# A change to a kernel

A Trainium2 kernel in raw Bass for eight cores. Each change is traced through the code before it is run; then its result is given, and at the end why.

## The inputs

From the reference program:

~~~python
D_MODEL = 1024
BATCH = 8
SEQ = 2048
DEPTH = 4
DEC_BATCH = 128
DEC_SEQ = 4
PAST_LEN = 16384
PAGE_SIZE = 128
N_MIXERS = 4
D_FF = 2816
FFN_HALF = 0.5
EPS = 1e-6
CONV_A_WIDTH = 31
CONV_B_WIDTH = 3
GMLP_WIDTH = D_MODEL
CHUNK = 128
C_HEADS = 8
C_HEAD_DIM = GMLP_WIDTH // C_HEADS
POOL_WINDOWS = (2, 4, 8, 16)
POOL_GROUPS = len(POOL_WINDOWS)
POOL_GROUP_DIM = D_MODEL // POOL_GROUPS
POOL_PAD = max(POOL_WINDOWS) - 1
kernel_name = "hybrid_conv_gmlp_pool_decoder_step"
def setup_inputs(seed: int = 0) -> dict:
    key = jax.random.key(seed)
    ks = jax.random.split(key, 26)
    def nrm(k, shape, scale):
        return jax.random.normal(k, shape, jnp.float32) * scale
    D = D_MODEL
    return {
        "x_prompt": nrm(ks[0], (BATCH, SEQ, D), 1.0),
        "x_sample": nrm(ks[1], (DEC_BATCH, DEC_SEQ, D), 1.0),
        "state_conv_a": nrm(ks[2], (DEC_BATCH, CONV_A_WIDTH - 1, D), 0.5),
        "state_conv_b": nrm(ks[3], (DEC_BATCH, CONV_B_WIDTH - 1, D), 0.5),
        "state_pool": nrm(ks[4], (DEC_BATCH, POOL_PAD, D), 1.0),
        "norm_g": 1.0 + nrm(ks[5], (DEPTH, 6, D), 0.05),
        "ffn_w_in": nrm(ks[6], (DEPTH, 2, D, 2 * D_FF), D ** -0.5),
        "ffn_w_down": nrm(ks[7], (DEPTH, 2, D_FF, D), D_FF ** -0.5),
        "a_w_in": nrm(ks[8], (D, 2 * D), D ** -0.5),
        "a_conv_w": nrm(ks[9], (CONV_A_WIDTH, D), CONV_A_WIDTH ** -0.5),
        "a_conv_b": nrm(ks[10], (D,), 0.02),
        "a_ln_g": 1.0 + nrm(ks[11], (D,), 0.05),
        "a_ln_b": nrm(ks[12], (D,), 0.02),
        "a_w_out": nrm(ks[13], (D, D), D ** -0.5),
        "b_w_in": nrm(ks[14], (D, 3 * D), D ** -0.5),
        "b_conv_w": nrm(ks[15], (CONV_B_WIDTH, D), CONV_B_WIDTH ** -0.5),
        "b_w_out": nrm(ks[16], (D, D), D ** -0.5),
        "c_w_in": nrm(ks[17], (D, 2 * GMLP_WIDTH), D ** -0.5),
        "c_ln_g": 1.0 + nrm(ks[18], (GMLP_WIDTH,), 0.05),
        "c_ln_b": nrm(ks[19], (GMLP_WIDTH,), 0.02),
        "c_ws": nrm(ks[20], (C_HEADS, CHUNK, CHUNK), CHUNK ** -0.5),
        "c_bs": 1.0 + nrm(ks[21], (C_HEADS, CHUNK), 0.1),
        "c_w_out": nrm(ks[22], (GMLP_WIDTH, D), GMLP_WIDTH ** -0.5),
        "d_w_group": nrm(ks[23], (POOL_GROUPS, POOL_GROUP_DIM, POOL_GROUP_DIM), POOL_GROUP_DIM ** -0.5),
        "d_scale": 1.0 + nrm(ks[24], (D,), 0.1),
    }
~~~

## The kernel

This version passes the check below. Parts that the changes do not touch are left out, as marked.

~~~python
import contextlib
import heapq
import numpy as np
import concourse.bass as bass
import concourse.mybir as mybir
from concourse.bass_utils import run_bass_kernel_spmd
F32 = mybir.dt.float32
BF16 = mybir.dt.bfloat16
AF = mybir.ActivationFunctionType
ALU = mybir.AluOpType
NCORES = 8
D = 1024
# ... lines 13 to 24 left out
CT = 256
# ... lines 26 to 28 left out
STAGES = [('F', 0, 0), ('M', 0, 0), ('F', 0, 1), ('F', 1, 0), ('M', 1, 0), ('F', 1, 1),
          ('F', 2, 0), ('M', 2, 0), ('F', 2, 1), ('F', 3, 0), ('F', 3, 1)]
NSTG = len(STAGES)
# ... lines 32 to 37 left out
class Eng:
# ... lines 39 to 43 left out
    def wait_ge(self, sem, v):
        if self.e is None or self.seen.get(id(sem), 0) >= v:
            return
        self.seen[id(sem)] = v
        self.e.wait_ge(sem, v)
# ... lines 49 to 76 left out
class Sig:
# ... lines 78 to 81 left out
        self.at = {}
    def up(self, key, by=1):
        self.n += by
        self.at[key] = self.n
        return self.sem, by
    def of(self, key, strict=True):
        assert not strict or key in self.at, (self.name, key)
        return self.sem, (self.at[key] if strict else self.at.get(key, 1))
# ... lines 90 to 93 left out
        self.P = 64 if self.split else 128
# ... lines 95 to 98 left out
class Cols:
    def __init__(self, idx, off, npr, ns, toks):
        self.idx, self.off, self.npr, self.ns, self.toks = idx, off, npr, ns, toks
        self.n = npr + ns
        self.sl = slice(off, off + self.n)
def group_tiles(g):
    toks = list(range(8)) + ([8] if g == 0 else [])
    mix = [Cols(0, 0, 384, 0, [0, 1, 2]), Cols(1, 384, 384, 0, [3, 4, 5]), Cols(2, 768, 256, NS if g == 0 else 0, [t for t in toks if t > 5])]
    ffn = mix if g == 0 else [Cols(0, 0, 512, 0, [0, 1, 2, 3]), Cols(1, 512, 512, 0, [4, 5, 6, 7])]
    return toks, mix, ffn
def build_plan():
    plan = []
    srcs = []
    def cast(key, spec):
        plan.append((key, 'cast', len(srcs)))
        srcs.append(spec)
    for i, (kind, l, s) in enumerate(STAGES):
        if kind == 'M' and l == 0:
            for q in range(4):
                cast(('ai', q, 0), ('in', 'a_w_in', q * 256))
                cast(('ai', q, 1), ('in', 'a_w_in', D + q * 256))
            for j in range(2):
                for key in (('W', 2 * j), ('W', 2 * j + 1), ('C', j), ('F', j)):
                    plan.append((key, 'lent', None))
            for j in range(2, 4):
                plan.append((('F', j), 'lent', None))
            for kb in range(4):
                cast(('ao', kb), ('row', 'a_w_out', kb))
        elif kind == 'M' and l == 1:
            for q in range(4):
                for part in (2, 1, 0):
                    cast(('bi', q, part), ('in', 'b_w_in', part * D + q * 256))
# ... lines 131 to 140 stand in the diff
            for q in range(NQ):
                if i == KD and q == 8:
                    for j in range(2):
                        plan.append((('sp32', j), 'raw', ('sp', j)))
                    for j in range(2):
                        plan.append((('sphl', j), 'lent', None))
                cast(('fi', i, q, 0), ('ffi', l, s, q * 256))
                cast(('fi', i, q, 1), ('ffi', l, s, DFF + q * 256))
            if i == KD:
                for j in range(2):
                    plan.append((('dw32', j), 'raw', ('dw', j)))
                plan.append((('ds', 0), 'raw', ('ds', 0)))
                plan.append((('dwb', 0), 'lent', None))
            for kb in range(NQ):
                cast(('fd', i, kb), ('ffd', l, s, kb))
                if i == KD and kb == 5:
                    plan.append((('lo', 0), 'lent', None))
                    plan.append((('hi', 0), 'lent', None))
                    plan.append((('gpm', 0), 'raw', ('g', 3 * 6 + 3)))
                    plan.append((('gpf', 0), 'raw', ('g', 3 * 6 + 4)))
# ... lines 161 to 163 left out
        self.big, self.nbytes, self.top = big, nbytes, 0
    def at(self, off, shape, dt):
        n = int(np.prod(shape))
        nb = n * (4 if dt == F32 else 2)
        assert off % 4 == 0 and nb % 4 == 0 and off + nb <= self.nbytes, ("SBUF", off, nb, self.nbytes)
        v = self.big[:, off // 4:(off + nb) // 4]
        if dt != F32:
            v = v.bitcast(dt)
        names = "abcde"[:len(shape)]
        if len(shape) > 1:
            v = v.rearrange("p (%s) -> p %s" % (" ".join(names), " ".join(names)), **{names[i]: shape[i] for i in range(len(shape) - 1)})
        return v
# ... lines 176 to 184 left out
class Order:
    def __init__(self):
        self.heap = []
        self.n = 0
    def add(self, task, at=None):
        t = next(task, None) if at is None else at
        if t is not None:
            self.n += 1
            heapq.heappush(self.heap, (t, self.n, task))
    def upto(self, t):
        while self.heap and self.heap[0][0] <= t:
            due, n, task = heapq.heappop(self.heap)
            self.add(task)
    def play(self):
        self.upto(1e18)
def build_program():
# ... lines 201 to 204 left out
        return nc.dram_tensor(name, shape, F32, kind="ExternalInput").ap()
    def dout(name, shape):
        return nc.dram_tensor(name, shape, F32, kind="ExternalOutput").ap()
# ... lines 208 to 232 left out
    with contextlib.ExitStack() as st:
# ... lines 234 to 239 left out
        big = st.enter_context(nc.sbuf_tensor("big", [128, SB_BYTES // 4], F32))
# ... lines 241 to 312 left out
        SLOT, PREV, DUE, REL, LDV = {}, {}, {}, {}, {}
        HOLDS = []
        pet, BK, COL, BUF, XNS = {}, {}, {}, {}, {}
        ORD = {}
        strict = [False]
        def at(s, key):
            return sig(s).of(key, strict[0])
        def up(s, key, by=1):
# ... lines 321 to 325 left out
        def slot_at(key, shape, dt=BF16, off=0):
            return A.at(ring0 + SLOT.get(key, 0) * SLOT_BYTES + off, shape, dt)
        def loaded(key):
            return sig(land_sig(key)).of(key, strict[0])
        def land_sig(key):
            return RAW[key[1]] if key[1] in RAW else 'ld%d' % SLOT.get(key, 0)
        def prev(key):
            return [at(*x) for x in PREV.get(key, ())]
# ... lines 334 to 337 left out
        def via(k, t):
            i = k % NSTG
            kind, l, s = STAGES[i]
            if t == 8:
                return 'pe'
            if kind == 'M' and l == 0:
                return 'pe'
            if kind == 'M' and l == 2:
                return 'pe' if t < 3 else 'dma'
            if kind == 'M':
                return 'dma'
            return 'pe' if t >= 7 else 'dma'
        def kseq(k, t):
            return sum(len(groups[x // NSTG][0]) for x in range(k)) + groups[k // NSTG][0].index(t)
        C_SQ, C_RS, C_H, C_SQ2, C_RS2, C_X, C_T, C_XN = 0.2, 1.6, 2.8, 4.1, 5.5, 6.7, 8.2, 8.9
        def silu_time(k, ct, c):
            return pet[('ln', k, ct)] + 0.2 + (2.6 if ct != 's' else 0.9) * (1 + c // 4) + 0.5 * (c % 4)
        XR_ITEMS = {}
# ... lines 356 to 377 stand in the diff
            def bank(key, free_by, n=1):
                if n == 2 and P.ptr % 2:
                    P.ptr = (P.ptr + 1) % 8
                b = P.ptr
                P.ptr = (P.ptr + n) % 8
                for i in range(n):
                    for x in P.own[b + i]:
                        e.wait_ge(*at(*x))
                    P.own[b + i] = free_by
# ... lines 387 to 390 left out
            def xn_wait(k, toks):
                for t in toks:
                    while (k, t) not in XNS:
                        due, n, task = heapq.heappop(P.bg.heap)
                        P.t = max(P.t, due)
                        P.bg.add(task)
                    s, T = XNS[(k, t)]
                    P.t = max(P.t, T)
                    e.wait_ge(*at(s, (k, t)))
            def chan_group(out, wv, c0, nt):
                for kc in range(8):
                    m = e.matmul(out, lhsT=wv[:, kc, c0:c0 + 128], rhs=xn[:, kc, nt.sl], start=(kc == 0), stop=(kc == 7))
                P.t += 8 * cost(nt.n)
# ... lines 404 to 410 stand in the diff
                out = bk(b).bitcast(BF16)
                for c in range(tk.w // 128):
# ... lines 413 to 416 left out
                XNS[(k, t)] = ('ac_xn', P.t + 1.5)
            def chain_out(k, t, T, last=False):
# ... lines 419 to 425 stand in the diff
                else:
                    XNS[(k2, t)] = ('tr%d' % (kseq(k2, t) % 3), Tx + 4.5)
# ... lines 428 to 430 left out
            def ffn_in(k):
# ... lines 432 to 435 left out
                for q, n in in_order(k, nts, lead):
                    nt = nts[n]
                    if i == KD and g == 0 and (q, n) == (NQ - 1, 0):
                        P.bg.add(past_sums(g))
                    for j in (2 * q, 2 * q + 1):
                        P.bg.upto(P.t)
                        xn_wait(k, nt.toks)
                        for part, s in ((0, 'pe_gate'), (1, 'pe_up')):
# ... lines 444 to 449 left out
                            REL[key] = (P.t, [(s, (k, n, j))])
                        ORD[k].append((n, j))
            def tok_tile(k, t, lhs, keys, ready, last):
                tk = TOK[t]
                P.bg.upto(P.t)
# ... lines 455 to 457 left out
                for kb, key in enumerate(keys):
                    ready(kb)
                    e.wait_ge(*loaded(key))
                    wv = slot_at(key, [2, D])
                    for kc in (2 * kb, 2 * kb + 1):
# ... lines 463 to 466 left out
                    if kb == len(keys) - 1:
                        m.then_inc(*up('pe_tok', (k, t)))
                        mark(('tok', k, t))
                    elif last:
                        m.then_inc(*up('pe_wd', key))
                    if last:
                        REL[key] = (P.t, [('pe_tok', (k, t))] if kb == len(keys) - 1 else [('pe_wd', key)])
            def ffn_down(k):
                g, i = divmod(k, NSTG)
                toks, _, nts = groups[g]
                keys = [(g, 'fd', i, kb) for kb in range(NQ)]
# ... lines 478 to 484 stand in the diff
                for t in toks[:-1] if final else toks:
                    n = next(x.idx for x in nts if t in x.toks)
                    def ready(kb):
                        for j in (2 * kb, 2 * kb + 1):
                            e.wait_ge(*at('dv_g', (k, n, j)))
                    tok_tile(k, t, lambda kc, tk: gb[:, kc, tk.sl], keys, ready, t == toks[-1])
                    if i == KD:
                        P.bg.add(pool_mixer(k, t, P.t))
                    else:
# ... lines 494 to 499 stand in the diff
                P.bg.upto(P.t)
                b = bank(('tok', k, t), [], 2)
                for hf in range(2):
                    for kb, key in enumerate(keys):
                        for j in (2 * kb, 2 * kb + 1):
# ... lines 505 to 507 left out
                        for kc in (2 * kb, 2 * kb + 1):
# ... lines 509 to 512 left out
                for key in keys:
                    REL[key] = (P.t, [])
            def mixer_a(k):
                g = k // NSTG
# ... lines 517 to 524 stand in the diff
                            key = (g, 'ai', c // 2, part)
                            b = bank((s, k, nt.idx, c), [('ac_sg', (k, nt.idx, c)) if part else ('dv_glu', (k, nt.idx, c))])
                            e.wait_ge(*loaded(key))
                            m = chan_group(bk(b)[:, 0:nt.n], slot_at(key, [8, 256]), (c % 2) * 128, nt)
                            m.then_inc(*up(s, (k, nt.idx, c)))
                            mark((s, k, nt.idx, c))
                            REL[key] = (P.t, [(s, (k, nt.idx, c))])
                        ORD[k].append((nt.idx, c))
                def conv(i):
                    ct, hf, si = items[i]
                    x = i % NXB[g]
                    n = CT if ct != 's' else NS
                    for c in item_cs(items[i]):
                        P.bg.upto(P.t)
                        b = bank(('cv', k, ct, c), [('ac_cv', (k, ct, c)), ('dv_cv', (k, ct, c))])
                        e.wait_ge(*at('xr%d' % x, (k, i)))
                        if ct != 's':
                            e.wait_ge(*at('dv_xr', (k, i)))
                        e.wait_ge(*at('dv_W', (k, c // 2)))
                        wv = slot_at((g, 'W', c // 2), [64, 32])
                        for r in range(8):
                            for q in range(4):
                                if ct == 's':
                                    rhs = xrs[x][:, q, c % 2, r * 64:r * 64 + 64]
                                else:
                                    rhs = xr[x][:, q, c % 4, 4 * r:4 * r + CT]
                                m = e.matmul(bk(b)[32 * q:32 * q + 32, 0:n], lhsT=wv[:, (c % 2) * 32 + r * 4 + q, :], rhs=rhs, start=(r == 0), stop=(r == 7))
                        P.t += 8 * (n / 2400.0 + 0.0145)
                        m.then_inc(*up('pe_cv', (k, ct, c)))
                        mark(('cv', k, ct, c))
                        mark(('cvi', k, i))
                    for w in range(4):
                        REL[(g, 'W', w)] = (P.t, [('pe_cv', (k, ct, c))])
                    if ct != 's' or si % 2 == 1:
                        P.bg.add(stats(ct, hf), P.t + 2.2)
                def stats(ct, hf):
                    nb = 2 if ct != 's' else 1
                    Pn = 128 if ct != 's' else NS
                    ch = half_no(ct, hf)
                    cbv = slot_at((g, 'C', ch % 2), [4, CT if ct != 's' else NS])
# ... lines 565 to 573 left out
                    m.then_inc(*up('pe_st', (k, ct, hf)))
                    P.t += 0.06 * 8 * nb
                    mark(('st', k, ct, hf))
                    REL[(g, 'C', ch % 2)] = (P.t, [('pe_st', (k, ct, hf))])
# ... lines 578 to 583 left out
                    for i, c0 in enumerate((nb, 4)):
                        for kk in range(nb):
                            m = e.matmul(bk(b)[:, i * 256 + kk * 128:i * 256 + kk * 128 + Pn], lhsT=L[0:Pn, c0 + kk:c0 + kk + 1].broadcast_to([Pn, 128]),
# ... lines 587 to 594 left out
                    if ct >= 2:
                        for h2 in range(2):
                            REL[(g, 'F', 2 * (ct % 2) + h2)] = (T, [('ac_ln', (k, ct, 4 * h2 + 3))])
                keys = [(g, 'ao', kb) for kb in range(4)]
                def outs(ts):
                    for t in ts:
                        ct = 's' if t == 8 else t // 2
                        while (k, ct) not in normed:
                            due, n, task = heapq.heappop(P.bg.heap)
                            P.t = max(P.t, due)
                            P.bg.add(task)
                        P.bg.upto(silu_time(k, ct, 0))
                        def ready(kb):
                            P.t = max(P.t, silu_time(k, ct, 2 * kb + 1) + 0.7)
# ... lines 609 to 631 stand in the diff
                ORD[k] = []
                order = [(q, n) for n in range(3) for q in range(2)] + [(q, n) for q in (2, 3) for n in range(3)]
                for q, n in order:
                    nt = nts[n]
                    for c in (2 * q, 2 * q + 1):
                        P.bg.upto(P.t)
                        xn_wait(k, nt.toks)
                        for part, s, free in ((2, 'pe_bx', 'ac_sg'), (1, 'pe_bc', 'dv_z'), (0, 'pe_bb', 'dv_yb')):
# ... lines 640 to 645 left out
                            REL[key] = (P.t, [(s, (k, n, c))])
                        ORD[k].append((n, c))
                T0 = P.t - 7.0
                keys = [(g, 'bo', kb) for kb in range(4)]
                for t in toks:
                    n = next(x.idx for x in nts if t in x.toks)
                    def ready(kb):
                        e.wait_ge(*at('dv_yb', (k, n, 2 * kb)))
# ... lines 654 to 660 stand in the diff
                ORD[k] = []
                vkeys = [(g, 'cv', kb) for kb in range(4)]
                okeys = [(g, 'co', kb) for kb in range(4)]
                def vpart(nt):
                    for t in nt.toks:
                        tk = TOK[t]
                        P.bg.upto(P.t)
                        xn_wait(k, [t])
                        b = bank(('v', k, t), [('ac_v', (k, t))], 2)
                        for kb, key in enumerate(vkeys):
                            e.wait_ge(*loaded(key))
                            wv = slot_at(key, [2, D])
                            for kc in (2 * kb, 2 * kb + 1):
# ... lines 674 to 676 left out
                            if kb < 3 and t == toks[-1]:
                                m.then_inc(*up('pe_wd', key))
                                REL[key] = (P.t, [('pe_wd', key)])
                        m.then_inc(*up('pe_v', (k, t)))
                        mark(('v', k, t))
                        REL[vkeys[3]] = (P.t, [('pe_v', (k, t))])
                def upart(nt):
                    for c in range(8):
                        key = (g, 'cu', c // 2)
                        P.bg.upto(P.t)
# ... lines 687 to 691 left out
                        REL[key] = (P.t, [('pe_u', (k, nt.idx, c))])
                def spart(nt):
                    for hh in range(8):
                        P.bg.upto(P.t)
                        b = bank(('s', k, nt.idx, hh), [('dv_s', (k, nt.idx, hh))])
                        for t in nt.toks:
                            e.wait_ge(*at('dv_vh', (k, t)))
                            v = vh[BUF.get(('vh', k, t), 0)]
# ... lines 700 to 707 left out
                def outs(ts):
                    for t in ts:
                        n = next(x.idx for x in nts if t in x.toks)
                        def ready(kb):
                            e.wait_ge(*at('dv_us', (k, n, 2 * kb)))
                            e.wait_ge(*at('dv_us', (k, n, 2 * kb + 1)))
                        tok_tile(k, t, lambda kc, tk: xn[:, kc, tk.sl], okeys, ready, t == toks[-1])
                        chain_out(k, t, P.t)
# ... lines 716 to 722 left out
                T0 = P.t
                upart(nts[2])
# ... lines 725 to 731 stand in the diff
                for j in range(2):
                    e.wait_ge(*at('dv_sphl', j))
# ... lines 734 to 742 left out
                for j in range(2):
                    REL[(g, 'sphl', j)] = (P.t, [('pe_sp', 0)])
            def pool_mixer(k, t, T):
# ... lines 746 to 757 left out
                for c in range(8):
                    g4 = c // 2
                    cs = slice(c * 128, (c + 1) * 128)
                    if tk.split:
                        ln, ch = tk.parts[c // 4][0], slice((c % 4) * 128, (c % 4) * 128 + 128)
                        e.matmul(dp[:, c * 128:c * 128 + 64], lhsT=hi[ln, ch], rhs=Bn[ln, g4, :], start=True, stop=False)
                        m = e.matmul(dp[:, c * 128:c * 128 + 64], lhsT=lo[ln, ch], rhs=Bn[ln, g4, :], start=False, stop=True)
                    elif first:
                        x32 = tmp[BUF.get(('x32', k, t), 0)]
# ... lines 767 to 781 left out
                e.wait_ge(*at('dv_dwb', k))
# ... lines 783 to 791 left out
                T2 = P.t + C_T
                if t == groups[g][0][-1]:
                    for nm in ('lo', 'hi', 'dwb'):
                        REL[(g, nm, 0)] = (P.t, [('pe_dm', (k, t))] + ([('dhs', k)] if g + 1 < NG and nm != 'dwb' else []))
                    for nm in ('gpm', 'gpf'):
                        REL[(g, nm, 0)] = (T2, [('dv_x', (k + 1, t))])
# ... lines 798 to 811 left out
            def setup_bs():
# ... lines 813 to 815 left out
                M = tmp[1]
                m = e.matmul(bk(b)[:, 0:64], lhsT=M[0:16, 0:128], rhs=M[0:16, 0:64], start=True, stop=True)
# ... lines 818 to 824 stand in the diff
            P.bg.add(setup_bs())
            for k in range(NK):
                kind, l, s = STAGES[k % NSTG]
                mark(('stage', k))
                if kind == 'F':
                    ffn_in(k)
                    mark(('down', k))
# ... lines 832 to 834 left out
            P.bg.play()
# ... lines 836 to 841 left out
        def h_ready(k2, t):
            if k2 % NSTG == 0:
                return 'x%d' % t, (k2, t)
            return ('dd_h' if (k2 - 1) % NSTG == KD else 'dv_h'), (k2 - 1, t)
        def h_time(k2, t):
            return pet[('x', k2, t)] - (C_T - C_SQ2)
        def xbuf(k2, t):
            return kseq(k2, t) % 3
# ... lines 850 to 853 left out
        def act_program(e):
            O = Order()
            sg_free, gate_free = {}, {}
            rot = {3: 0, 2: 0}
            def sg_take(key, n):
# ... lines 859 to 861 left out
                for (w2, i2), x in gate_free.items():
                    if w2 != w or i2 == i:
                        e.wait_ge(*at(*x))
# ... lines 865 to 871 stand in the diff
                if 'junk' in sg_free:
                    e.wait_ge(*at(*sg_free['junk']))
# ... lines 874 to 879 left out
            def pre(k2, t):
                tk = TOK[t]
                yield h_time(k2, t)
                e.wait_ge(*at(*h_ready(k2, t)))
                square(h[:, t, 0:tk.w], t, ('r2', k2, t), 'ac_sq2', (k2, t))
                if ('xt', k2, t) in pet:
                    yield pet[('xt', k2, t)] + 0.3
                    e.wait_ge(*at('pe_x', (k2, t)))
                    bb = bk(BK[('x', k2, t)]).bitcast(BF16)
# ... lines 889 to 892 left out
                    e.activation(out=o_, in_=i_, func=AF.Copy).then_inc(*up('ac_xn', (k2, t)))
# ... lines 894 to 923 left out
            def a_state(k):
                for c in range(8):
                    yield pet[('pe_av', k, 0, c)] + 8.0
# ... lines 927 to 929 left out
            def a_sample(k):
                for c in range(8):
                    yield pet[('pe_av', k, 2, c)] + 1.6
# ... lines 933 to 935 left out
            def a_tail(k):
                yield pet[('pe_av', k, 2, 7)] + 3.0
                e.wait_ge(*at('dv_glf', 7))
                e.activation(out=gluf[:, :, 0:30], in_=gluf[:, :, 0:30], func=AF.Copy, scale=0.5).then_inc(*up('ac_glf', 0))
            def a_conv(k, it):
                g = k // NSTG
                ct, hf, si = it
                n = CT if ct != 's' else NS
                ch = half_no(ct, hf)
                cbv = slot_at((g, 'C', ch % 2), [4, n])
# ... lines 946 to 957 stand in the diff
                    e.activation(out=cbv[:, c - 4 * hf, 0:n], in_=ps, func=AF.Identity, bias=vT[:, c, V_ACB:V_ACB + 1]).then_inc(*up('ac_cv', (k, ct, c)))
            def a_silu(k, ct):
                g = k // NSTG
                n = CT if ct != 's' else NS
                c0 = 1024 if ct == 's' else ct * CT
                for c in range(8):
# ... lines 964 to 966 left out
                    e.activation(out=xn[:, c, c0:c0 + n], in_=fv[:, c % 4, 0:n], func=AF.Silu,
# ... lines 968 to 1056 left out
            for k in range(NK):
                kind, l, s = STAGES[k % NSTG]
# ... lines 1059 to 1089 left out
        def dve_program(e):
# ... lines 1091 to 1118 left out
            def pre(k2, t):
# ... lines 1120 to 1128 left out
                e.wait_ge(*at('po_r2', (k2, t)))
                if k2 and (k2 - 1) % NSTG == KD:
                    e.wait_ge(*loaded(((k2 - 1) // NSTG, 'gpf', 0)))
                    gp = slot_at(((k2 - 1) // NSTG, 'gpf', 0), [D], F32)
                else:
                    e.wait_ge(*at('gr', k2 - 1) if k2 else at('ac_g0', 0))
# ... lines 1135 to 1158 left out
            def post_last(k, t):
# ... lines 1160 to 1171 left out
                c0, c1 = col(('rl', 0)), col(('rl', 1))
                e.scalar_tensor_tensor(out=c0, in0=c0, scalar=4.0 * EPS, in1=c1, op0=ALU.add, op1=ALU.add).then_inc(*up('dv_rsl', 0))
                yield pet[('lasth', 1)] + 2.5
                e.wait_ge(*at('po_rl', 0))
                for i in range(2):
                    e.wait_ge(*at('dv_tl', i))
                    e.scalar_tensor_tensor(out=tmp[x][:, hs[i]], in0=tmp[x][:, hs[i]], scalar=c0, in1=h[:, t, hs[i]], op0=ALU.mult, op1=ALU.add).then_inc(*up('dv_hl', i))
            def ffn(k):
# ... lines 1180 to 1182 left out
                for x, (n, j) in enumerate(ORD[k]):
                    nt = nts[n]
                    yield pet[('pe_up', k, n, j)] + 0.15
                    if x == 0 and prior[0] == 'M':
                        if prior[1] == 0:
                            e.wait_ge(*at('osap', 0) if g == NG - 1 else at('osan', 0))
                        elif prior[1] == 1 and g == 0:
                            e.wait_ge(*at('osbn', 0))
                        elif prior[1] == 2 and g == 0:
# ... lines 1192 to 1194 left out
                    w, i = BUF.get(('sg', k, n, j), (3, 0))
# ... lines 1196 to 1205 left out
                    e.tensor_copy(out=glub[:, :, 0:30], in_=glu_halo[:, :, :]).then_inc(*up('dv_gpad', ('h', k)))
                e.memset(glub[:, :, 30 + GP:32 + GP], 0.0).then_inc(*up('dv_gpad', k))
# ... lines 1208 to 1214 stand in the diff
                    e.wait_ge(*at('po_set', 'ss3'))
                    e.tensor_tensor(out=slot_at((g, 'W', i), [64, 32]), in0=sstack.unsqueeze(1).broadcast_to([128, 64, 32]),
                                    in1=wex[:, i * 64:(i + 1) * 64].unsqueeze(2).broadcast_to([128, 64, 32]), op=ALU.mult).then_inc(*up('dv_W', (k, i)))
            def a_glu(k):
                g = k // NSTG
                nts = groups[g][1]
                for n, c in ORD[k]:
                    nt = nts[n]
                    yield pet[('pe_av', k, n, c)] + 0.15
                    e.wait_ge(*at('pe_av', (k, n, c)))
                    e.wait_ge(*at('ac_sg', (k, n, c)))
                    w, i = BUF.get(('sg', k, n, c), (3, 0))
                    s = sg3[i]
                    ps = bk(BK[('pe_av', k, n, c)])
# ... lines 1229 to 1235 left out
            def a_halo(k):
                g = k // NSTG
                yield pet[('pe_av', k, 2, 7)] + 1.5
                e.wait_ge(*at('dv_glu', (k, 2, 7)))
                e.tensor_copy(out=glu_halo[:, :, :], in_=glub[:, :, GP:GP + 30]).then_inc(*up('dv_halo', g))
            def a_replica(k, i):
                g = k // NSTG
                ct, hf, si = XR_ITEMS[g][i]
# ... lines 1244 to 1272 left out
                    e.tensor_scalar(out=fv[:, c % 4, 0:n], in0=bk(BK[('cv', k, ct, c)])[:, 0:n], scalar1=vT[:, c, V_ACB:V_ACB + 1], scalar2=None,
                                    op0=ALU.add).then_inc(*up('dv_cv', (k, ct, c)))
            def a_norm(k, ct):
# ... lines 1276 to 1282 left out
                e.wait_ge(*at('pe_st', (k, ct, 0)))
# ... lines 1284 to 1286 left out
                e.wait_ge(*at('pe_st', (k, ct, 1)))
# ... lines 1288 to 1442 left out
            def d_past(k):
                g = k // NSTG
                for j, n in enumerate((128, 112)):
                    yield pet[('down', k)] - 18.5 + 2 * j
                    e.wait_ge(*at('ac_sph', j))
                    hl = slot_at((g, 'sphl', j), [2, D])
# ... lines 1449 to 1455 stand in the diff
                e.wait_ge(*loaded((g, 'ds', 0)))
                for i in range(2):
                    e.wait_ge(*loaded((g, 'dw32', i)))
                    wv = slot_at((g, 'dw32', i), [2, 2, 256], F32)
                    for gi in range(2):
# ... lines 1461 to 1467 stand in the diff
                tk = TOK[t]
# ... lines 1469 to 1481 left out
                yield T + C_T + 1.1
# ... lines 1483 to 1568 left out
            for k in range(NK):
                kind, l, s = STAGES[k % NSTG]
# ... lines 1571 to 1602 left out
        def xr_waits(e, k, i):
            g = k // NSTG
            ct, hf, si = XR_ITEMS[g][i]
# ... lines 1606 to 1616 left out
            if i >= NXB[g]:
                p = XR_ITEMS[g][i - NXB[g]]
# ... lines 1619 to 1621 left out
        def xr_piece(k, i, s_, q):
            g = k // NSTG
            ct, hf, si = XR_ITEMS[g][i]
# ... lines 1625 to 1632 left out
        def pool_program(e):
            O = Order()
# ... lines 1635 to 1639 left out
                e.tensor_tensor(out=s, in0=s, in1=nhalf[0:s.shape[0], 0:n], op=ALU.pow).then_inc(*up(name, key))
            def loads():
# ... lines 1642 to 1648 stand in the diff
                        e.wait_ge(*at('x%d' % (0, 0, 3, 3, 6, 6, 6, 7)[i], (0, (0, 0, 3, 3, 6, 6, 6, 7)[i])))
                    if key in HELD:
                        e.wait_ge(*at(*HELD[key]))
# ... lines 1652 to 1717 left out
        outs = {}
        def sp_program(e):
            O = Order()
            outs.clear()
            def store(name, key, out, in_):
                e.dma_start(out=out, in_=in_).then_inc(*up(name, key, 16))
                outs[name] = key
# ... lines 1725 to 1750 left out
            def norm_rows(k):
                g, i = divmod(k, NSTG)
                kind, l, s = STAGES[i]
                r0 = 6 * l
                if kind == 'M':
                    rows = r0 + 3, r0 + 4
                elif s == 0:
                    rows = r0 + 1, r0 + 2
                else:
                    rows = r0 + 5, (r0 + 6 if l < 3 else 0)
# ... lines 1761 to 1767 stand in the diff
                        e.wait_ge(*at('dv_x32', (k - 1, t)))
                    else:
# ... lines 1770 to 1777 left out
            def pre(k2, t):
                if (k2, t) in XNS and XNS[(k2, t)][0][0:2] == 'tr':
                    yield pet[('x', k2, t)]
                    e.wait_ge(*at('dv_x', (k2, t)))
                    e.dma_start(out=xn[:, :, TOK[t].sl], in_=xmb[xbuf(k2, t)][0:128, :], transpose=True).then_inc(*up('tr%d' % xbuf(k2, t), (k2, t), 16))
            def final(k, t):
# ... lines 1784 to 1786 left out
                if k == NK - 1 and t == last_tok(k):
                    x = BUF.get(('dv_tmp', k, t), 0)
# ... lines 1789 to 1793 left out
                i = BUF.get(('dv_tmp', k, t), 0)
# ... lines 1795 to 1800 left out
            def raw(key, kind, arg):
                yield DUE[key]
# ... lines 1803 to 1895 left out
            for k in range(NK):
                kind, l, s = STAGES[k % NSTG]
                g = k // NSTG
                O.add(norm_rows(k))
                if (kind, l) == ('M', 0):
                    for i in range(len(XR_ITEMS[g])):
                        O.add(a_replica(k, i))
                    O.add(a_out(k))
                elif (kind, l) == ('M', 1):
                    O.add(b_out(k))
                elif (kind, l) == ('M', 2) and g == 0:
# ... lines 1907 to 1911 left out
            for name, key in outs.items():
                e.wait_ge(*at(name, key))
        HELD, LAND = {}, {}
        def place_loads():
# ... lines 1916 to 1919 left out
            for key, kind, arg in plan:
                f, s = heapq.heappop(free)
# ... lines 1922 to 1938 stand in the diff
                heapq.heappush(free, (T, s))
            for (x, g), keys in together.items():
# ... lines 1941 to 1970 left out
def _weight_stream(W):
    plan1, srcs = build_plan()
    out = np.empty((len(srcs), 128, SLOT_EL), np.float32)
    def cols(w, c0):
        return w.reshape(8, 128, -1)[:, :, c0:c0 + 256].transpose(1, 0, 2).reshape(128, SLOT_EL)
# ... lines 1976 to 1987 left out
def kernel(x_prompt, x_sample, state_conv_a, state_conv_b, state_pool,
# ... lines 1989 to 2026 left out
    def get(i, name, shape):
        return np.asarray(R[i][name], dtype=np.float32).reshape(shape)
# ... lines 2029 to 2042 left out
~~~

## The check

Each version is built for the chip and then run in the instruction-level simulator with its race detector on. The run must end, and the outputs must be finite and agree with the reference within bounds. A version can fail by a data race, a semaphore race, a deadlock, NaN or inf, wrong values, a read of memory that it has not written, or a refusal by the build. The simulator fills memory that was never written with NaN and refuses most reads of bytes that still belong to an earlier tile. The race detector takes semaphore waits and drains, with what follows from them, as order. Queue order serves between TensorE's matmuls and transposes, except in the row-tile case below; on another engine it does not order a compute instruction's write after an earlier compute instruction's read, whatever the distance. It also counts as data races, when nothing orders them, two engines on one PSUM bank and 32-partition quadrant, reads included; two matmuls from different row tiles of one tiling mode into one bank and quadrant; and two Pool instructions in which different Q7 cores both read or both write the same 16 partitions, the cores being counted from each operand's start partition. A wait on an engine's compute instruction covers its earlier compute instructions. Most reads of SBUF or PSUM bytes last written under another tensor's name are refused, padding included.

## Change 1, to the kernel above

~~~diff
--- before.py
+++ after.py
@@ -131,10 +131,10 @@
             for kb in range(4):
                 cast(('bo', kb), ('row', 'b_w_out', kb))
         elif kind == 'M':
+            for kb in range(4):
+                cast(('cv', kb), ('rowv', 'c_w_in', kb))
             for q in range(4):
                 cast(('cu', q), ('in', 'c_w_in', q * 256))
-            for kb in range(4):
-                cast(('cv', kb), ('rowv', 'c_w_in', kb))
             for kb in range(4):
                 cast(('co', kb), ('row', 'c_w_out', kb))
         else:
@@ -356,22 +356,26 @@
         for g in range(NG):
             it = [(ct, hf, None) for ct in range(GP // CT) for hf in range(2)]
             if g == 0:
-                it += [('s', i // 2, i) for i in range(4)]
+                it = it[0:5] + [('s', 0, 0)] + it[5:6] + [('s', 0, 1), ('s', 1, 2)] + it[6:7] + [('s', 1, 3)] + it[7:8]
             XR_ITEMS[g] = it
         NXB = {0: 2, 1: 3}
         def item_cs(it):
             ct, hf, si = it
             return [2 * si, 2 * si + 1] if ct == 's' else list(range(4 * hf, 4 * hf + 4))
+        def half_before(g, ct, hf):
+            cts = [x[0] for x in XR_ITEMS[g] if x[1] == hf]
+            return cts[cts.index(ct) - 1]
         def half_no(ct, hf):
             return 2 * (GP // CT) + hf if ct == 's' else 2 * ct + hf
         class Pe:
             t = 0.0
+            lastx = 0.0
             ptr = 0
             own = {}
             bg = None
         def pe_program(e):
             P = Pe()
-            P.t, P.ptr, P.own, P.bg = 17.0, 0, {b: [] for b in range(8)}, Order()
+            P.t, P.lastx, P.ptr, P.own, P.bg = 17.0, 0.0, 0, {b: [] for b in range(8)}, Order()
             XNS.clear()
             HOLDS.clear()
             normed = set()
@@ -404,7 +408,7 @@
                 return m
             def transposes(k, t):
                 tk = TOK[t]
-                yield pet.get(('x', k, t), P.t)
+                yield pet[('x', k, t)] + (4.0 if t == 8 else 1.0)
                 b = bank(('x', k, t), [('ac_xn', (k, t))])
                 e.wait_ge(*at('dv_x', (k, t)))
                 x = xmb[kseq(k, t) % 3]
@@ -419,7 +423,8 @@
                 if k % NSTG == NSTG - 1 and (k // NSTG == NG - 1 or t == 8):
                     return
                 k2 = k + 1
-                Tx = T + C_T + (10.0 if k % NSTG == NSTG - 1 else 0.0)
+                Tx = max(T + C_T + (10.0 if k % NSTG == NSTG - 1 else 0.0), P.lastx + 4.2)
+                P.lastx = Tx
                 pet[('x', k2, t)] = Tx
                 if via(k, t) == 'pe':
                     P.bg.add(transposes(k2, t))
@@ -478,7 +483,7 @@
                 final = k == NK - 1
                 if i == KD:
                     for key in (('dw32', 0), ('dw32', 1), ('ds', 0)):
-                        REL[(g,) + key] = (P.t + 10.0, [('dv_dwb', k)])
+                        REL[(g,) + key] = (P.t - 2.0, [('dv_dwb', k)])
                     if g == 0:
                         for j in range(2):
                             REL[(g, 'sp32', j)] = (P.t - 15.0, [('dv_sphl', j)])
@@ -494,6 +499,8 @@
                         chain_out(k, t, P.t)
                 if final:
                     last_tile(k, toks[-1], keys)
+                elif i == NSTG - 1:
+                    HOLDS.append((P.t - 8.0, P.t + 9.0, 'x7', k + 1, 7))
             def last_tile(k, t, keys):
                 tk = TOK[t]
                 n = 1
@@ -517,8 +524,8 @@
                 toks, nts, _ = groups[g]
                 items = XR_ITEMS[g]
                 ORD[k] = []
-                def proj(nt):
-                    for c in range(8):
+                def proj(nt, c0, c1):
+                    for c in range(c0, c1):
                         P.bg.upto(P.t)
                         xn_wait(k, nt.toks)
                         for part, s in ((1, 'pe_ag'), (0, 'pe_av')):
@@ -609,23 +616,36 @@
                             e.wait_ge(*at('ac_ln', (k, ct, 2 * kb + 1)))
                         tok_tile(k, t, lambda kc, tk: xn[:, kc, tk.sl], keys, ready, t == toks[-1])
                         chain_out(k, t, P.t)
-                proj(nts[0])
-                proj(nts[1])
+                proj(nts[0], 0, 8)
+                proj(nts[1], 0, 4)
                 conv(0)
+                proj(nts[1], 4, 8)
                 conv(1)
-                proj(nts[2])
+                proj(nts[2], 0, 2)
                 conv(2)
+                proj(nts[2], 2, 5)
                 conv(3)
-                outs([0, 1])
+                proj(nts[2], 5, 8)
                 conv(4)
+                outs([0])
                 conv(5)
-                outs([2, 3])
-                conv(6)
-                conv(7)
-                outs([4])
-                for i in range(8, len(items)):
-                    conv(i)
-                outs(toks[5:])
+                outs([1])
+                if g == 0:
+                    conv(6)
+                    outs([2])
+                    conv(7)
+                    conv(8)
+                    outs([3])
+                    conv(9)
+                    conv(10)
+                    outs([4])
+                    conv(11)
+                    outs([5, 6, 7, 8])
+                else:
+                    conv(6)
+                    outs([2])
+                    conv(7)
+                    outs([3, 4, 5, 6, 7])
             def mixer_b(k):
                 g = k // NSTG
                 toks, nts, _ = groups[g]
@@ -654,7 +674,7 @@
                         e.wait_ge(*at('dv_yb', (k, n, 2 * kb + 1)))
                     tok_tile(k, t, lambda kc, tk: yb_b[:, kc, tk.sl], keys, ready, t == toks[-1])
                     chain_out(k, t, P.t)
-                HOLDS.append((T0, pet[('x', k + 1, toks[-1])] + 2.0, k + 1, 7))
+                HOLDS.append((T0, pet[('x', k + 1, toks[-1])] + 2.0, XNS[(k + 1, 7)][0], k + 1, 7))
             def mixer_c(k):
                 g = k // NSTG
                 toks, nts, _ = groups[g]
@@ -725,7 +745,7 @@
                 outs([0, 1])
                 spart(nts[2])
                 outs(toks[2:])
-                HOLDS.append((T0, pet[('x', k + 1, toks[-1])] + 2.0, k + 1, 7))
+                HOLDS.append((T0, pet[('x', k + 1, toks[-1])] + 2.0, XNS[(k + 1, 7)][0], k + 1, 7))
             def past_sums(g):
                 yield P.t
                 b = bank('sp', [('ac_ss', 0)])
@@ -818,7 +838,7 @@
                 m.then_inc(*up('pe_set', 'bs'))
             start_tasks()
             for t in groups[0][0]:
-                Tf = (19.0, 20.5, 22.0, 27.0, 29.0, 31.0, 35.0, 37.0, 38.5)[t]
+                Tf = (17.5, 19.2, 20.9, 27.0, 29.0, 31.0, 35.0, 37.0, 38.5)[t]
                 pet[('x', 0, t)] = Tf
                 P.bg.add(transposes(0, t))
             P.bg.add(setup_tc())
@@ -865,7 +885,7 @@
                 BUF[('sg',) + key] = (w, i)
                 return (sg2w if w == 2 else sg3)[i][:, 0:n], (w, i)
             def first():
-                yield 13.0
+                yield 13.5
                 e.wait_ge(*at('pe_g0', 0))
                 e.activation(out=gpre, in_=bk2(BK['g0']), func=AF.Copy).then_inc(*up('ac_g0', 0))
             def junk_free(name, key):
@@ -946,12 +966,11 @@
                 sqv = slot_at((g, 'C', ch % 2), [4, n], BF16, 2048)
                 for c in item_cs(it):
                     yield pet[('cv', k, ct, c)] + 0.15
-                    if ch < 2:
+                    if ct == 0:
                         for s in prev((g, 'C', ch)):
                             e.wait_ge(*s)
                     else:
-                        pc, ph = ((ch - 2) // 2, ch % 2)
-                        e.wait_ge(*at('pe_st', (k, pc, ph)))
+                        e.wait_ge(*at('pe_st', (k, half_before(g, ct, hf), hf)))
                     e.wait_ge(*at('pe_cv', (k, ct, c)))
                     ps = bk(BK[('cv', k, ct, c)])[:, 0:n]
                     e.activation(out=sqv[:, c - 4 * hf, 0:n], in_=ps, func=AF.Square, bias=vT[:, c, V_ACB:V_ACB + 1])
@@ -1208,7 +1227,7 @@
             def a_weights(k):
                 g = k // NSTG
                 for i in range(4):
-                    yield pet[('pe_av', k, 0, 2 * i)] + 1.0
+                    yield pet[('pe_av', k, 0, 4)] + 4.0 * i
                     for s in prev((g, 'W', i)):
                         e.wait_ge(*s)
                     e.wait_ge(*at('cst', 0))
@@ -1449,7 +1468,7 @@
                     e.tensor_tensor(out=hl[0:n, 1, :], in0=slot_at((g, 'sp32', j), [D], F32)[0:n, :], in1=hl[0:n, 0, :], op=ALU.subtract).then_inc(*up('dv_sphl', j))
             def d_weights(k):
                 g = k // NSTG
-                yield pet[('down', k)] + 3.0
+                yield pet[('down', k)] - 8.0
                 for s in prev((g, 'dwb', 0)):
                     e.wait_ge(*s)
                 dwb = slot_at((g, 'dwb', 0), [4, 2, 256])
@@ -1461,7 +1480,7 @@
                         gg = 2 * i + gi
                         m = e.tensor_tensor(out=dwb[:, gg, :, :], in0=wv[:, gi, :, :],
                                             in1=slot_at((g, 'ds', 0), [D], F32)[:, gg * 256:(gg + 1) * 256].unsqueeze(1).broadcast_to([128, 2, 256]), op=ALU.mult)
-                        yield pet[('down', k)] + 3.0 + 1.0 * gg
+                        yield pet[('down', k)] - 8.0 + 1.0 * gg
                 m.then_inc(*up('dv_dwb', k))
             def d_tile(k, t):
                 g = k // NSTG
@@ -1642,7 +1661,7 @@
                 for i, (key, kind, arg) in enumerate(plan):
                     if kind != 'cast':
                         continue
-                    yield DUE[key]
+                    yield max(DUE[key], (4.0, 4.0, 20.0, 20.0, 30.0, 30.0, 30.0, 30.0)[i] if i < 8 else 31.0)
                     for s in prev(key):
                         e.wait_ge(*s)
                     if i < 8:
@@ -1761,7 +1780,7 @@
                 need = groups[(k - 1) // NSTG][0] if k else []
                 now = groups[g][0]
                 T = max([pet[('x', k, t)] for t in now] + [pet[('tok', k - 1, t)] for t in need])
-                yield T + 0.3
+                yield T + 12.0
                 for t in need:
                     if (k - 1) % NSTG == KD:
                         e.wait_ge(*at('dv_tmp', (k - 1, t)))
@@ -1922,17 +1941,17 @@
                 SLOT[key] = s
                 PREV[key] = back[s]
                 if kind != 'lent':
-                    t = max(t, f + 0.3)
-                    for a, b, k2, t2 in HOLDS:
+                    t = max(t, f + 0.3, d - 4.0)
+                    for a, b, s2, k2, t2 in HOLDS:
                         if a <= t < b:
                             t = b
-                            HELD[key] = XNS[(k2, t2)][0], (k2, t2)
+                            HELD[key] = s2, (k2, t2)
                     x = land_sig(key)
                     count[x] = count.get(x, 0) + 16
                     sig(x).at[key] = count[x]
                     if kind == 'raw':
                         together.setdefault((x, key[0]), []).append(key)
-                    d = max(t + 1.5, d) + (4.2 if kind == 'cast' else 2.5)
+                    d = max(t + 2.0, d) + (3.2 if kind == 'cast' else 2.5)
                     LAND[key] = d
                 DUE[key] = max(t, f)
                 T, back[s] = REL[key]
~~~

### Trace

1. The diff, in order.
 - `build_plan`: the `cv` casts precede `cu`.
 - `XR_ITEMS[0]`: the sample items move from the end into the middle; `half_before` is new.
 - `Pe.lastx` is new. `transposes` starts at `pet + 4.0` or `+ 1.0`. `chain_out` spaces `Tx` by 4.2.
 - `REL` of `dw32`/`ds` moves to `P.t - 2.0`; `HOLDS` gains an `x7` entry after stage 10.
 - `mixer_a`: `proj` is split by channel, and conv and outs are interleaved.
 - `HOLDS` tuples carry a semaphore name; the `Tf` list changes; `first` starts at 13.5.
 - `a_conv`: the wait for the C slot goes through `half_before`.
 - `a_weights`, `d_weights`, `loads` and `norm_rows` get new times; `place_loads` gets new timing constants.

2. Load order. `cast` appends the source and its index together, and `_weight_stream` calls the same `build_plan()`, so `cv` still reads `cv` data. The first eight casts remain the `fi` keys of stage 0, so the `if i < 8` table is unaffected. This closes.

3. The item list. The base has eight items: (0,0) (0,1) (1,0) (1,1) (2,0) (2,1) (3,0) (3,1). The new list is 0:(0,0) 1:(0,1) 2:(1,0) 3:(1,1) 4:(2,0) 5:(s,0,0) 6:(2,1) 7:(s,0,1) 8:(s,1,2) 9:(3,0) 10:(s,1,3) 11:(3,1). Group 0 calls conv 0 to 11 once each, in order; group 1 calls 0 to 7. Outs cover 0..8 and 0..7 once, with `toks[-1]` last, so weight releases still come last.

4. C slots. Does a new half overwrite a C slot still being read? `half_no('s', hf)` is 8+hf, so the slot is hf. For hf=0 the list of ct is [0,1,2,s,s,3]; `half_before` gives 2 for 's' (first index 3) and 's' for 3. hf=1 gives the same list. `a_conv` therefore waits on `pe_st` of (2,hf) before the sample half, and of ('s',hf) before ct 3. The second sample item waits again on (2,hf), and both items write disjoint channels. ct 0 still uses `prev`. Closed by the line `half_before(g, ct, hf), hf`.

5. Can that wait deadlock? Stats go to the background at `P.t + 2.2`. The tightest case is conv(10), whose stats (s,1) must precede the evacuation of conv(11). Each ct channel adds 8*(256/2400+0.0145) = 0.97, so stats are issued after about three channels of conv(11), holding about three of eight banks. Stats (s,1) need only the evacuation of items 8 and 10, which wait for (2,1), issued after conv(6). No cycle.

6. Does s share an F slot with ct 2? `REL` of F is set only for `ct >= 2` with numbers, from `ac_ln` of that ct. With s formerly last, sharing F 0/1 would have left those releases too early, so the printed releases imply separate storage for s. The lines that choose `fv` are left out.

7. Split projection. `ORD[k]` appends (0,0..7), (1,0..7), (2,0..7), the same order as before, so `dv_glu` and `ac_sg` counts keep their meaning. conv(0) needs columns of nts[0], done. conv(2), ct 1, channels 0-3, needs glub columns 256..541, token 511 at most, inside nts[1], done. conv(4) needs token 767 at most, inside nts[1], done. No replica waits for a projection queued behind its conv.

8. `a_silu` overwrites xn. ct 0 writes 0..255 after stats (0,1), queued behind conv(1), past nts[0]. ct 1 writes 256..511 after stats (1,1), behind conv(3) and past all of nts[1]. ct 2, ct 3 and s follow conv(4) and so follow all of nts[2]. The chain through `pe_st` orders them; TensorE matmuls complete in program order, as the Trainium skill's TensorE page states.

9. Lent slots. conv(2) and conv(3) now precede the end of nts[2], and `ai` keys are released there. If F 2 or F 3 sat in an `ai` slot released only after its conv, VectorE would wait on TensorE while TensorE wants banks back. At most 8 `ai` + 10 lent = 18 slots avoid that. The KD stage already holds 11 `fd` + dwb + four more, 16, besides prefetch. The slot count is left out, so this stays open.

10. `d_weights` at down-8. It waits on `prev` of dwb and on dw32. With a ring of 16 or more, the slot given to dwb was released several q steps back, each near 14 units, well before down-8. `dv_dwb` is then signalled near down-5, before the new release at -2. Closes.

11. The new hold. `HOLDS.append((P.t - 8.0, P.t + 9.0, 'x7', k + 1, 7))` delays loads until x7 of group 1. Could the Pool queue wait there before work that x7 needs? Held keys get `DUE` at P.t+9. Token 7 of stage 10 ended one token tile before P.t, and its rsqrt task falls about 1.6 after that. The r2 task of (11,7) falls 2.7 before `pet`, about P.t+6 or earlier. Both precede the held load. `fd` weights of stage 10 were needed from the first token, tens of units earlier, so none lies in the window. `h_ready` uses the same name and key, so the wait has a setter. The raw task's use of HELD is left out.

12. The other holds. `XNS[(k + 1, 7)][0]` is evaluated at the end of mixer_b and mixer_c; `via` gives 'dma' for t=7 there, and `chain_out` stores the entry at once. No missing key.

13. `transposes` uses `pet[('x', k, t)]`; `chain_out` sets it before adding the task, and the start loop sets it for k=0. `xn_wait` pops the heap until XNS exists, so later starts cannot leave it unset.

14. `norm_rows` at T+12. The first post of stage k follows all its input projections, far beyond 12 units after the last x. `gr` is still waited on by its readers. Later issue only strengthens the write-after-read side.

15. Start. The square for (0,0) falls at 17.5-4.1 = 13.4, before `first` at 13.5. The square waits on x0, not on `ac_g0`; `first` follows. The casts at 20 and 30 wait on x3 and x6, which come from other queues. No cycle.

16. Weighing. Every printed reorder keeps its wait by key. The riskiest new access is ct 3 and s alternating in the C slots, closed by the `pe_st` wait through `half_before`. What remains is unseen: the slot count against F 2/3, and the scratch of `a_norm` under the new order 0,1,2,s,3. A pass is forecast, with deadlock as the main alternative.

Verdict before the run: it passes the check (chance of passing: 70 in 100).

### Result

The version passed the check.

## Why change 1 passed

A near version failed with a data race:

~~~text
RaceCondition: Single-core race (core 0)
WRITE(big) without proper synchronization with prior op READ(big) which is PE instruction #3522, but this WRITE is only synchronized with PE instructions through #3521. The current op is SDMA packets on SWDGE queue 0 (qPoolDynamic) engines 0,1,2,3,4,5,6,7,8,9,10,11,12,13,14,15 (#57 on engine 0).
Prior Instruction I-4000 :  PE Matmult out=[dt.float32@ps2_set:[[1024, 128], [1, 512]]] in=[dt.bfloat16@big_set+57712:[[106416, 128], [1, 512]], dt.bfloat16@big_set+41584:[[106416, 128], [1, 128]]] start_tensor_calc=True stop_tensor_calc=False tile_size=(128, 128) tile_position=(0, 0) 
[cut]
~~~

From that version to this one:

~~~diff
--- before.py
+++ after.py
@@ -484,5 +484,5 @@
                 if i == KD:
                     for key in (('dw32', 0), ('dw32', 1), ('ds', 0)):
-                        REL[(g,) + key] = (P.t + 10.0, [('dv_dwb', k)])
+                        REL[(g,) + key] = (P.t - 2.0, [('dv_dwb', k)])
                     if g == 0:
                         for j in range(2):
@@ -641,5 +641,5 @@
                     outs([4])
                     conv(11)
-                    outs([5, 8, 6, 7])
+                    outs([5, 6, 7, 8])
                 else:
                     conv(6)
@@ -1469,5 +1469,5 @@
             def d_weights(k):
                 g = k // NSTG
-                yield pet[('down', k)] + 3.0
+                yield pet[('down', k)] - 8.0
                 for s in prev((g, 'dwb', 0)):
                     e.wait_ge(*s)
@@ -1481,5 +1481,5 @@
                         m = e.tensor_tensor(out=dwb[:, gg, :, :], in0=wv[:, gi, :, :],
                                             in1=slot_at((g, 'ds', 0), [D], F32)[:, gg * 256:(gg + 1) * 256].unsqueeze(1).broadcast_to([128, 2, 256]), op=ALU.mult)
-                        yield pet[('down', k)] + 3.0 + 1.0 * gg
+                        yield pet[('down', k)] - 8.0 + 1.0 * gg
                 m.then_inc(*up('dv_dwb', k))
             def d_tile(k, t):
~~~

The easiest thing to break was the final output order. `tok_tile` is called with `t == toks[-1]`, and only that call records the slots as free in `REL[key] = ...`: on `pe_wd`, which it alone signals, for every slot but the last, and on its own `pe_tok` for the last. In group 0 `toks[-1]` is 8, so tile 8 must be the last reader of the four `ao` slots. `outs([5, 6, 7, 8])` keeps that; the kernel before the change had it through `outs(toks[5:])`.

The near version has `outs([5, 8, 6, 7])`. Tile 8 releases the slots, then tiles 6 and 7 read them again. The message fits. A Pool-queue load writes `big`, ordered only through PE #3521, while #3522 is a 128-partition, 512-column matmul with start set and stop clear, the form of the first matmul of a token tile. Of the token tiles, the differing `outs` line lets only 6 and 7 of group 0 read a slot after its recorded release, so #3522 belongs to one of them; the message does not name which. The other differing lines move the time of `d_weights` on VectorE and the planned release time of `dw32` and `ds`. VectorE reads those slots, and their release stays on `dv_dwb`, so these lines do not uncover a matmul's read.

The rule comes from the code and the message: a load waits on the release recorded for its slot, and a later read is not covered. The alternating C slots are kept by the `pe_st` wait through `half_before`.

On a chip. No chip run of this version is shown, and a pass in the simulator leaves that open.

The trace in hindsight. The forecast was right. Step 3 decided it: "with `toks[-1]` last, so weight releases still come last". Step 16 ranked the C slots above it.

Step 5 is false: "after about three channels of conv(11)". `outs([4])` stands between, and its sixteen 512-column matmuls exceed the 2.2 delay, so stats (s,1) precede conv(11)'s first channel.

Step 11's "about P.t+6 or earlier" is not settled by the printed lines. Tx is at least T+18.2, so r2 falls at T+15.5, and T precedes P.t by tile 8 alone, whose cost line is left out. At 44 matmuls of 512 columns it would be about 9.4, which gives P.t+6; a cheaper tile 8 puts r2 later. The absence of a cycle does not rest on this: the held load waits on `x7`, and r2 follows a square that itself waits on `x7`.

Step 15 is false: "wait on x3 and x6"; the eighth cast waits on x7.

Steps 6, 7, 9 and 10 rested partly on left-out lines; the result settles 9's slot count and 16's scratch for the simulator.

To carry over. When token tiles are reordered and one fixed tile (`toks[-1]`) signals the release of shared weight slots, check that this tile is still the last to read them in every group's order.
